# A change to a kernel

A Trainium2 kernel in Tile. Each change is traced through the code before it is run; then its result is given, and at the end why.

## The inputs

From the reference program:

~~~python
D_MODEL = 1024
BATCH = 1
SEQ = 512
DEPTH = 2
EPS = 1e-6
MLA_HEADS = 4
MLA_NOPE = 128
MLA_ROPE = 64
MLA_V = 128
MLA_Q_RANK = 384
MLA_KV_RANK = 256
MLA_ROPE_BASE = 10000.0
Q_BLOCK = 128
GLA_HEADS = 4
GLA_DK = 32
GLA_DV = 64
GLA_GATE_RANK = 16
GLA_GATE_NORM = 16.0
GLA_CHUNK = 64
RET_HEADS = 4
RET_DK = 32
RET_DV = 64
RET_CHUNK = 64
RET_ROPE_BASE = 10000.0
D_MIX = MLA_HEADS * MLA_V + GLA_HEADS * GLA_DV + RET_HEADS * RET_DV
IN_SIZES = (MLA_Q_RANK, MLA_KV_RANK, MLA_ROPE,
            GLA_HEADS * GLA_DK, GLA_HEADS * GLA_DK, GLA_HEADS * GLA_DV, GLA_GATE_RANK, GLA_HEADS * GLA_DV,
            RET_HEADS * RET_DK, RET_HEADS * RET_DK, RET_HEADS * RET_DV, RET_HEADS * RET_DV)
D_IN = sum(IN_SIZES)
D_FF = 2816
CONV_W = 3
DEPTH_2 = 1
HEAD_DIM = 64
BRANCH_WIDTH = D_MODEL // 2
A_GROUPS = ((128, 1), (512, 4), (2048, 16))
A_HEADS = BRANCH_WIDTH // HEAD_DIM
B_HEADS = BRANCH_WIDTH // HEAD_DIM
B_KV_HEADS = B_HEADS // 4
M_HEADS = 4
N_MEM = 256
def setup_inputs(seed=0):
    out = dict(first_inputs(seed))
    for name, value in second_inputs(seed + 1).items():
        if name != "x":
            out[name + "_2"] = value
    return out
def setup_inputs(seed=0):
    import zlib
    import numpy as np
    out = dict(_drawn_inputs(seed))
    spreads = {}
    factors = {'mla_q_norm': 3.836,
     'gla_b_gate': 8.0,
     'gla_out_norm': 7.28,
     'ret_out_norm': 7.267,
     'ffn_norm': 2.8,
     'ffn_conv_b': 3.773,
     'q_norm_2': 8.0,
     'k_norm_2': 8.0,
     'g_mem_2': 4.842}
    for name, (base, spread) in spreads.items():
        noise = np.random.default_rng([zlib.crc32(name.encode()), seed]).standard_normal(out[name].shape)
        drawn = base * np.exp(spread * noise) if base else spread * noise
        out[name] = __import__('jax').numpy.asarray(drawn.astype(out[name].dtype))
    for name, factor in factors.items():
        out[name] = (out[name] * factor).astype(out[name].dtype)
    return out
~~~

## The kernel

This version passes the check below. Parts that the changes do not touch are left out, as marked.

~~~python
import math
from contextlib import ExitStack
import numpy as np
import concourse.bass as bass
import concourse.tile as tile
from concourse import mybir
F32 = mybir.dt.float32
F32R = mybir.dt.float32r
I32 = mybir.dt.int32
AF = mybir.ActivationFunctionType
OP = mybir.AluOpType
AX = mybir.AxisListType.X
PSUM = bass.MemoryType.PSUM
S = 512
D = 1024
EPS = 1e-6
NEG = -1e30
FF = 2816
NP_FF = FF // 128
CHUNKS = ((0, 6), (6, 12), (12, 17), (17, 22))
MASKED = (8, 4, 2, 1, 0)
GBUFS = 43
DBANKS = 3
PACE = dict(
    rank2=11.0,
    rank1=4.0,
    in1=6.0,
    in2=5.0,
    kr2=4.0,
    kr1=9.0,
    gate1=12.5,
    gate2=6.0,
    gla=1.3,
    mix1=1.5,
    mix2=5.0,
    mix3=0.75,
    ret1=2.0,
    ret2=1.0,
    mla=0.9,
    ffn1=5.0,
    ffn2=5.0,
# ... lines 42 to 47 stand in the diff
    com4=1.5,
    com5=1.25,
    op=1.0,
    gqa1=0.88,
    gqa2=1.5,
    cross=2.0,
)
SIZES1 = (384, 256, 64, 128, 128, 256, 16, 256, 128, 128, 256, 256)
OFF1 = [0]
for _s in SIZES1:
    OFF1.append(OFF1[-1] + _s)
(CQ, CKV, KR, GQ, GK, GV, GLR, GG, RQ, RK, RV, RG) = OFF1[:12]
def _span(a, n):
    return list(range(a, a + n))
BQ2 = 4608
MQ2 = BQ2 + 768
GA2 = MQ2 + 512
MG2 = GA2 + 1536
PAIRED = [64 * h + d for i in range(4) for h in (i, i + 4) for d in range(64)]
ROPE64 = _span(0, 16) + _span(32, 16) + _span(16, 16) + _span(48, 16)
SWAP32 = _span(16, 16) + _span(0, 16)
def weight_groups():
    g = []
    for l in range(2):
        k8 = _span(0, D)
        def win(tag, cols):
            g.append(((l, tag), "w_in", l, k8, cols))
# ... lines 75 to 98 left out
        for c, (a, b) in enumerate(CHUNKS):
# ... lines 100 to 113 left out
    def two(tag, name, rows, cols):
        n = len(cols) // 256
        for i in range(n):
            g.append(((2, tag, i), name, 0, rows, cols[256 * i:256 * i + 256]))
    two("km", "w_mem_kv_2", k8, _span(0, 512))
    two("vm", "w_mem_kv_2", k8, _span(512, 512))
    for gi in range(3):
        for j, n in enumerate("qkv"):
            order = ROPE64 if n != "v" else range(64)
            two(f"a{n}{gi}", "w_in_2", k8, [1536 * j + 512 * gi + 64 * h + d for h in range(8) for d in order])
# ... lines 124 to 140 left out
def sub_groups():
    for key, name, l, rows, cols in weight_groups():
        kt = len(rows) // 128
        n = -(-kt * len(cols) // WMAX)
        step = -(-kt // n)
        for k in range(0, kt, step):
            yield key, k, name, l, rows[128 * k:128 * min(k + step, kt)], cols
def group_table():
    table, order, off = {}, [], 0
    for key, k, name, l, rows, cols in sub_groups():
        kt = len(rows) // 128
        assert kt * len(cols) <= WMAX
        order.append((off, k, kt, len(cols)))
        table.setdefault(key, []).append(len(order) - 1)
        off += 128 * kt * len(cols)
    return table, order
def pack_weights(inputs):
    parts = []
    for key, k, name, l, rows, cols in sub_groups():
        w = inputs[name][l][rows][:, cols]
        kt = len(rows) // 128
        parts.append(np.ascontiguousarray(w.reshape(kt, 128, len(cols)).transpose(1, 0, 2)).reshape(-1))
# ... lines 163 to 166 left out
def pack_vecs(inputs):
    cols, where, n = [], {}, 0
    def add(key, v):
        nonlocal n
        t = v.shape[0] // 128
        cols.append(v.reshape(t, 128).T)
# ... lines 173 to 175 left out
        for name, _ in vec_specs():
# ... lines 177 to 183 left out
    return np.ascontiguousarray(np.concatenate(cols, axis=1)), where
def shape_constants():
    f = np.float32
    cols, where, n = [], {}, 0
    def add(key, a):
        nonlocal n
        a = np.ascontiguousarray(np.asarray(a, dtype=f).reshape(128, -1))
        cols.append(a)
# ... lines 192 to 231 left out
    am0 = [np.abs(128 * t + q - (w + k)) <= 64 for t, w in ((0, 0), (1, 64), (3, 256))]
    add("am0", np.where(np.stack(am0, axis=1), 0.0, NEG))
    add("am1", np.where(np.abs(p[:, None] - p[None, :]) <= 64, 0.0, NEG))
    add("am2", np.where(p[:, None] // 32 == p[None, :] // 32, 0.0, NEG))
# ... lines 236 to 239 left out
    add("bc", c.reshape(4, 128, 64).transpose(1, 0, 2))
    add("bs", sn.reshape(4, 128, 64).transpose(1, 0, 2))
    add("sel", (p[:, None] % 32 < 16) & (p[:, None] % 8 == np.arange(512)[None, :] // 64))
    where["block1"] = n1
    return np.concatenate(cols, axis=1), where
class TileList:
    def __init__(self, tiles, per=0):
        self.tiles, self.per = tiles, per
# ... lines 248 to 289 left out
class Prog:
    def __init__(self, tc, ctx, aps, vec_at, cst_at, stop=None):
# ... lines 292 to 295 left out
        pool = lambda name, bufs, **k: ctx.enter_context(tc.tile_pool(name=name, bufs=bufs, **k))
# ... lines 297 to 306 left out
        self.T4 = [slice(t * 128, t * 128 + 128) for t in range(4)]
# ... lines 308 to 317 left out
        nc.scalar.activation(wr, warm, AF.Exp)
        ps = self.bank("warm")
        for _ in range(7):
# ... lines 321 to 326 left out
        self.ident = self.const(self.spool, "ident")
    def const(self, pool, key):
        a, n = self.cst_at[key]
        t = pool.tile([128, n], F32, name="c_" + key)
        self.nc.sync.dma_start(t, self.aps["cst"][:, a:a + n])
        return t
    def vec(self, key, i=0, n=1):
        a, _ = self.vec_at[key]
        return self.vecs[:, a + i:a + i + n]
    def gt(self, name, shape=(128, S), dtype=F32):
        return self.gp.tile(list(shape), dtype, name=name, tag="g", bufs=GBUFS)
# ... lines 338 to 342 left out
    def bank(self, name, shape=(128, S)):
        return self.psd.tile(list(shape), F32, name=name, tag="d", bufs=DBANKS)
    def mbank(self, name, shape=(128, S)):
        return self.psd.tile(list(shape), F32, name=name, tag="m", bufs=8 - DBANKS)
    def load(self, last):
        nc = self.nc
        while self.li <= min(last, len(self.order) - 1):
            off, k, kt, mc = self.order[self.li]
            n = kt * mc
            st = self.wst.tile([128, n], F32, name="wst", tag="wst")
            src = self.aps["w"]
            nc.sync.dma_start(st, bass.AP(tensor=src.tensor, offset=src.offset + off, ap=[[n, 128], [1, n]]))
            self.staged[self.li] = st
            self.li += 1
    def split_weight(self, i):
# ... lines 358 to 369 left out
        nc.scalar.activation(hi, s3, AF.Copy)
# ... lines 371 to 391 left out
        ps = [self.bank("ps") for _ in ws]
# ... lines 393 to 404 left out
        per = 512 // mc
        nb = -(-len(toks) // per)
        ps = [self.bank("pt", (128, per, mc)) for _ in range(nb)]
# ... lines 408 to 418 left out
        for _ in gen:
# ... lines 420 to 433 left out
        for _ in range(3):
# ... lines 435 to 447 left out
        ps = self.mbank("tsq", (128, 4, 128))
# ... lines 449 to 455 left out
        ps = self.mbank("rows", (128, 4, 128))
# ... lines 457 to 485 left out
    def sumsq(self, tiles, gain=None):
# ... lines 487 to 497 left out
    def layer(self, l):
        nc, T4, f, fill = self.nc, self.T4, self.f, self.fill
# ... lines 500 to 510 left out
        self.R, self.Rt = self.rstd(acc, D, "R", wait=PACE["in2"])
# ... lines 512 to 514 left out
        bc = [TileList([self.gt(n, dtype=F32R) for _ in range(4)]) for n in ("bch", "bcl")]
# ... lines 516 to 527 left out
        ps, pg = {}, {}
# ... lines 529 to 575 left out
        nc.scalar.activation(e, z, AF.Tanh, scale=0.5)
# ... lines 577 to 666 left out
    def rope64(self, out, ps, CR, SR, n=128, view=None):
# ... lines 668 to 675 left out
    def gla(self, l, bc):
        nc, c, z, T4, f = self.nc, self.c, self.z, self.T4, self.f
# ... lines 678 to 685 left out
        nc.scalar.activation(ea, ea, AF.Exp, scale=-1.0)
# ... lines 687 to 707 left out
        def factors(li, hs):
# ... lines 709 to 714 left out
            nc.vector.tensor_sub(v(d), v(b), v(b)[:, :, 1:2, 0:1].to_broadcast([128, nb, 2, hs]))
            nc.scalar.activation(v(d)[:, :, 0], v(d)[:, :, 0], AF.Exp, scale=-1.0)
            nc.scalar.activation(v(d)[:, :, 1], v(d)[:, :, 1], AF.Exp)
# ... lines 718 to 723 left out
        nc.scalar.activation(eb, b, AF.Exp)
        kd = self.gt("kd")
        b3 = b.rearrange("p (t i) -> p t i", t=4)
        nc.vector.tensor_sub(kd.rearrange("p (t i) -> p t i", t=4), b3[:, :, 127:].to_broadcast([128, 4, 128]), b3)
        nc.scalar.activation(kd, kd, AF.Exp)
# ... lines 729 to 731 left out
        f(PACE["gate2"])
        states = None
        for li, hs in enumerate(seq):
# ... lines 735 to 737 left out
            if li == 1:
                kps = self.mbank("kps")
# ... lines 740 to 742 left out
                nc.scalar.activation(kdt[:, :384], kps[:, :384], AF.Copy)
# ... lines 744 to 746 left out
            ps = [self.mbank("lv", (128, 4, 64)) for h in range(4)]
# ... lines 748 to 750 left out
            for t in range(4):
                for j0 in range(0, 128, step):
                    c0 = (j0 + off) % 64
                    a = t * 128 + j0
                    for h in range(4):
                        hp = slice(32 * h, 32 * h + 32)
                        nc.tensor.matmul(ps[h][j0:j0 + w, t, c0:c0 + w], ke[hp, a:a + w], qe[hp, a + off:a + off + w],
                                         start=True, stop=True, tile_position=(32 * h, j0))
            f(4 * PACE["gla"])
            for h in range(4):
                if hs == 64:
                    nc.scalar.activation(A[h][:64, :, 64:], ps[h][:64], AF.Copy)
                elif hs >= 16:
                    for j0 in range(0, 128, step):
                        r, cs = slice(j0, j0 + hs), slice(j0 % 64 + hs, j0 % 64 + 2 * hs)
                        nc.scalar.activation(D[h][r, :, cs], ps[h][r, :, cs], AF.Copy)
                else:
                    mi = MASKED.index(hs)
                    mk = c["gmask"][:, mi * 64:mi * 64 + 64].bitcast(I32)
                    nc.vector.copy_predicated(D[h], mk[:, None, :].to_broadcast([128, 4, 64]), ps[h])
            if hs == 0:
                for h in range(4):
                    for r in (slice(0, 64), slice(64, 128)):
                        nc.scalar.activation(A[h][r, :, r], D[h][r], AF.Copy)
        self.mix_out(l, "gg", "gla_out_norm", A, z["gv"], states, qg, bc, 0)
    def states(self, kdt, v, dec):
        nc, c = self.nc, self.c
        st = [None] + [self.gt("st", (128, 256)) for _ in range(3)]
        u = self.mbank("U", (128, 3, 64))
        for t in range(3):
            nc.gpsimd.memset(st[t + 1], 0.0)
            for h in range(4):
                hp = slice(32 * h, 32 * h + 32)
                nc.tensor.matmul(u[hp, t], kdt(t)[:, hp], v[t][:, 64 * h:64 * h + 64], start=True, stop=True)
        for t in range(3):
            for h in range(4):
                hp, cs = slice(32 * h, 32 * h + 32), slice(64 * h, 64 * h + 64)
                if t == 0:
                    nc.vector.tensor_copy(st[1][hp, cs], u[hp, 0])
                else:
                    nc.vector.scalar_tensor_tensor(st[t + 1][hp, cs], st[t][hp, cs], dec(t)[hp], u[hp, t],
                                                   op0=OP.mult, op1=OP.add)
        return st
    def mix_out(self, l, gkey, nkey, A, v, st, qg, bc, b0):
# ... lines 795 to 797 left out
        for tp in range(2):
            o = self.mbank("o", (128, 2, 256))
            first = True
            for j in range(2):
                t = 2 * tp + j
                if t:
                    nc.tensor.matmul(o[:, j], qg[:, t * 128:t * 128 + 128], st[t], start=first, stop=True,
                                     skip_group_check=True)
                    first = False
            for j in range(2):
                t = 2 * tp + j
                for h in range(4):
                    hd = slice(64 * h, 64 * h + 64)
                    for r in (slice(0, 64), slice(64, 128)):
# ... lines 812 to 815 left out
            nc.vector.tensor_reduce(v2[:, 8 * tp:8 * tp + 8], sq.rearrange("p (g d) -> p g d", g=8), AX, OP.add)
            os.append(o)
            f(PACE["mix1"])
        nc.vector.tensor_scalar(v2, v2, 1.0 / 64, EPS, op0=OP.mult, op1=OP.add)
# ... lines 820 to 822 left out
        for tp in range(2):
            y = self.gt("oy", (128, 2, 256))
            g8 = lambda x: x.rearrange("p t (h d) -> p (t h) d", h=4)
            nc.vector.tensor_mul(g8(y), g8(os[tp]), r[:, 8 * tp:8 * tp + 8, None].to_broadcast([128, 8, 64]))
            nc.vector.scalar_tensor_tensor(y, self.z[gkey][tp], 0.5, y, op0=OP.mult, op1=OP.mult)
            ys.append(y)
        f(PACE["mix2"])
        for pr in range(2):
            ps = self.mbank("oT", (128, 4, 128))
            for t in range(4):
                nc.tensor.transpose(ps[:, t, :], ys[t // 2][:, t % 2, 128 * pr:128 * pr + 128], self.ident)
            self.split(bc[0].tiles[b0 + pr], bc[1].tiles[b0 + pr], ps.rearrange("p t i -> p (t i)"),
                       self.vec((l, nkey), pr))
            f(PACE["mix3"])
    def ret(self, l, bc, late, more):
        nc, c, z, T4, f = self.nc, self.c, self.z, self.T4, self.f
# ... lines 839 to 841 left out
        for t in range(3):
            nc.vector.tensor_mul(kd[:, T4[t]].rearrange("p (h d) -> p h d", h=4),
                                 rqk[t][:, 128:].rearrange("p (h d) -> p h d", h=4),
                                 c["rkd"][:, :, None].to_broadcast([128, 4, 32]))
        qk = []
        for i in range(2):
            ps = self.mbank("rT")
# ... lines 849 to 851 left out
            nc.scalar.activation(t, ps, AF.Copy)
# ... lines 853 to 855 left out
        f(PACE["ret1"])
        st = self.states(lambda t: kd[:, T4[t]], z["rv"], lambda t: c["rdec"])
        qd = self.gt("qd")
        nc.vector.tensor_mul(qd.rearrange("p (t i) -> p t i", t=4), rq.rearrange("p (t i) -> p t i", t=4),
                             c["rqd"][:, None, :].to_broadcast([128, 4, 128]))
        A = []
        rd = c["rd"].rearrange("p (h i) -> p h i", h=4)
        ps = [self.mbank("rsc", (128, 4, 128)) for _ in range(4)]
        for t in range(4):
            for h in range(4):
                hp = slice(32 * h, 32 * h + 32)
                nc.tensor.matmul(ps[h][:, t, :], rk[hp, T4[t]], rq[hp, T4[t]], start=True, stop=True)
        for h in range(4):
            a = self.gt("rA", (128, 4, 128))
            nc.vector.tensor_mul(a, ps[h], rd[:, h:h + 1, :].to_broadcast([128, 4, 128]))
            A.append(a)
        f(4 * PACE["ret2"])
# ... lines 873 to 875 left out
        self.mix_out(l, "rg", "ret_out_norm", A, z["rv"], st, qd, bc, 2)
# ... lines 877 to 883 left out
    def mla(self, l, ya):
        nc, c, z, T4, f = self.nc, self.c, self.z, self.T4, self.f
# ... lines 886 to 890 left out
        scale = (128 + 64) ** -0.5
        P, PT, O, ST = {}, {}, {}, {}
        def score(i, u):
            qt, h = u
            nk = 128 * (qt + 1)
            if h == 0:
                ST[qt] = [self.small("sm", (4,)) for _ in range(4)]
            mx, ng, l1, _ = ST[qt]
            s = self.mbank("s")
# ... lines 900 to 905 left out
            nc.vector.tensor_tensor_reduce(p[:, :nk], s[:, :nk], c["causal"][:, 512 - nk:], 1.0, -3e38,
                                           OP.add, OP.max, mx[:, h:h + 1])
            nc.vector.tensor_scalar(ng[:, h:h + 1], mx[:, h:h + 1], -scale, None, op0=OP.mult)
            nc.scalar.activation(p[:, :nk], p[:, :nk], AF.Exp, bias=ng[:, h:h + 1], scale=scale,
                                 accum_out=l1[:, h:h + 1])
        def turn(i, u):
            qt, h = u
            nk = 128 * (qt + 1)
            pp = self.mbank("pp")
            for kt in range(qt + 1):
                nc.tensor.transpose(pp[:, T4[kt]], P[u][:, T4[kt]], self.ident)
            PT[u] = self.gt("pt")
            nc.scalar.activation(PT[u][:, :nk], pp[:, :nk], AF.Copy)
        def value(i, u):
            qt, h = u
            if h == 0:
                O[qt] = self.mbank("o", (128, 4, 128))
            for kt in range(qt + 1):
                nc.tensor.matmul(O[qt][:, h, :], PT[u][:, T4[kt]], v[kt][:, T4[h]], start=kt == 0, stop=kt == qt)
        def close(i, u):
# ... lines 926 to 932 left out
            nc.vector.tensor_mul(on, O[qt], rl[:, :, None].to_broadcast([128, 4, 128]))
# ... lines 934 to 936 left out
            nc.vector.tensor_scalar(ss, ss, 1.0 / 128, EPS, op0=OP.mult, op1=OP.add)
            tt = self.rsqrt(ss, "mr", (4,))
            nc.vector.tensor_mul(on, on, tt[:, :, None].to_broadcast([128, 4, 128]))
# ... lines 940 to 944 left out
        def turn_out(qt):
            yt = self.mbank("yt", (128, 4, 128))
# ... lines 947 to 950 left out
        self.skew(units, ((0, score), (2, turn), (3, value), (3, close), (6, put)), PACE["mla"])
# ... lines 952 to 958 left out
    def ffn(self, l):
# ... lines 960 to 965 left out
        for ci, (a, b) in enumerate(CHUNKS):
            fh = [self.gt("fh", dtype=F32R) for _ in range(b - a)]
            fl = [self.gt("fl", dtype=F32R) for _ in range(b - a)]
            for m in range(a, b):
                g = self.up_pair(l, m, R_at, fh[m - a], fl[m - a])
                if m == 0:
                    self.fill.add("up", g)
                    self.fill.credit = 0.0
                    self.f(PACE["ffn1"])
                    R_at["R"], _ = self.rstd(acc, D, "R", wait=PACE["ffn2"])
# ... lines 976 to 988 left out
    def up_pair(self, l, m, R_at, fh, fl):
        nc = self.nc
        ps = {}
# ... lines 992 to 995 left out
        ap = self.cst1.tile([128, S + 2], F32, name="apad", tag="apad", bufs=2)
# ... lines 997 to 999 left out
        nc.vector.tensor_scalar(cv, ap[:, 2:], self.vec((l, "ffn_conv_w2"), m), self.vec((l, "ffn_conv_b"), m),
                                op0=OP.mult, op1=OP.add)
        nc.vector.scalar_tensor_tensor(cv, ap[:, 1:S + 1], self.vec((l, "ffn_conv_w1"), m), cv,
                                       op0=OP.mult, op1=OP.add)
        nc.vector.scalar_tensor_tensor(cv, ap[:, 0:S], self.vec((l, "ffn_conv_w0"), m), cv,
                                       op0=OP.mult, op1=OP.add)
        nc.scalar.activation(cv, cv, AF.Silu)
        nc.vector.tensor_mul(cv, cv, R)
        nc.vector.tensor_mul(cv, cv, ps[1])
        self.split(fh, fl, cv)
    def run(self):
        nc, tc = self.nc, self.tc
        with tc.tile_pool(name="c1", bufs=1) as c1:
            self.cst1 = c1
            self.c = {k: self.const(c1, k) for k in self.cst_at["block1"] if k not in ("ident", "c64", "s64")}
            for l in range(2):
                self.layer(l)
                if self.stop == (l, "mix"):
                    break
                self.ffn(l)
                if self.stop == (l, "ffn"):
                    break
        if self.stop:
            nc.sync.dma_start(self.aps["out"].rearrange("t (k p) -> p k t", p=128), self.x)
            return
        with tc.tile_pool(name="c2", bufs=1) as c2:
            self.cst1 = c2
# ... lines 1027 to 1033 stand in the diff
        nc.vector.tensor_scalar(self.hb, self.vec("b_merge_2", 0, 24), 0.5, None, op0=OP.mult)
        self.z = {}
        self.norm2()
        for gi in range(3):
            fill.add(f"a{gi}", self.window_dense(gi))
        fill.add("b", self.gqa_dense())
        fill.add("ga", self.gate2("ga"))
        fill.add("mq", self.cross_dense())
        fill.add("gb", self.gate2("gb"))
        og, st = [], []
        self.stats = self.cst1.tile([128, 3, 4, 16], F32, name="stats")
# ... lines 1045 to 1051 stand in the diff
        fill.need("ga")
        opa = self.operand("ga", oa)
        merged = [self.gp.tile([128, 4, S], F32, name="mg", tag="g4", bufs=2) for _ in range(2)]
        self.merged = [merged[m // 4][:, m % 4] for m in range(8)]
        for i in range(4):
            fill.add(("br", 0, i), self.branch(0, i, opa))
        fill.add("gm", self.gate2("gm"))
        ob = self.gqa()
        fill.need("gb")
        opb = self.operand("gb", ob)
        for i in range(4):
            fill.add(("br", 1, i), self.branch(1, i, opb))
        fill.need("mq")
        om = self.cross()
        fill.need("gm")
        opm = self.operand("gm", om)
        for i in range(4):
            fill.add(("br", 2, i), self.branch(2, i, opm))
            if i == 1:
                fill.add("res", self.residual())
        fill.need()
        self.finish()
    def memory(self):
        nc = self.nc
        mt = [self.gt("mt", (128, 2, 256)) for _ in range(4)]
# ... lines 1077 to 1079 left out
        mh, ml = (self.gp.tile([128, 8, 256], F32R, name=n, tag="g4", bufs=2) for n in ("mh", "ml"))
        for k in range(8):
            self.split(mh[:, k], ml[:, k], mk[k], self.vec("g_mem_2", k))
# ... lines 1083 to 1086 left out
        def gen():
            for i in range(2):
                def ev(m, ps):
                    nc.vector.tensor_mul(km[i][:, m], ps[:, :256], R[:, :256])
                yield from self.dense((2, "km", i), mh, ml, 8, ev, n=256)
            for i in range(2):
                def ev(t, ps):
                    nc.scalar.activation(self.vm[t][:, 256 * i:256 * i + 256], ps, AF.Copy, scale=Rt[:, t:t + 1])
                yield from self.dense_tok((2, "vm", i), mh, ml, 8, ev, self.T4[:2])
        self.fill.add("mem", gen())
    def norm2(self):
# ... lines 1098 to 1104 left out
        f(PACE["pre1"])
        s1 = self.tok_sums(self.sumsq(xs), 1)
        f(PACE["pre2"])
        s2 = self.tok_sums(self.sumsq(xs, lambda k: self.vec("final_norm", k)), 1)
        nc.vector.tensor_scalar(s1, s1, 1.0 / D, EPS, op0=OP.mult, op1=OP.add)
# ... lines 1110 to 1112 left out
        nc.vector.tensor_scalar(s2, s2, 1.0 / D, EPS, op0=OP.mult, op1=OP.add)
# ... lines 1114 to 1116 left out
        self.Rt = self.cst1.tile([128, 4], F32, name="Rt2")
        nc.vector.tensor_copy(self.Rt, r2.rearrange("p t g -> p (t g)"))
        self.R = self.cst1.tile([128, S], F32, name="R2")
        nc.scalar.activation(self.R, self.rows(r2), AF.Copy)
# ... lines 1121 to 1124 left out
        nc.scalar.activation(R1, self.rows(r1), AF.Copy)
        for k in range(8):
            nc.vector.scalar_tensor_tensor(xs[k], xs[k], self.vec("final_norm", k), R1, op0=OP.mult, op1=OP.mult)
    def window_dense(self, gi):
        nc, T4, z = self.nc, self.T4, self.z
        r = (1, 4, 16)[gi]
# ... lines 1131 to 1133 left out
        for n, dst in (("q", q), ("k", k)):
            for i in range(2):
                def ev(m, ps):
                    self.rope64(dst[2 * i + m], ps, self.CR, self.SR, view=(flat, perm) if gi else None)
                yield from self.dense((2, f"a{n}{gi}", i), self.xh, self.xl, 8, ev)
        v = [self.gt("av") for _ in range(4)]
        vo = []
        if gi == 0:
            for i in range(2):
                def ev(t, ps):
                    nc.scalar.activation(v[t][:, 256 * i:256 * i + 256], ps, AF.Copy, scale=self.Rt[:, t:t + 1])
                yield from self.dense_tok((2, f"av{gi}", i), self.xh, self.xl, 8, ev, T4)
# ... lines 1146 to 1149 left out
        else:
            def turned(pr, vt):
                def go():
                    pv = self.mbank("pv")
                    for t in range(4):
                        nc.tensor.transpose(pv[:, T4[t]], vt[:, T4[t]], self.ident)
                    nc.scalar.activation(v[pr], pv, AF.Copy)
                return go
            for i in range(2):
# ... lines 1159 to 1162 left out
                yield from self.dense((2, f"av{gi}", i), self.xh, self.xl, 8, ev)
        z[f"a{gi}"] = q, k, v, vo
    def window(self, gi):
        nc, c, T4 = self.nc, self.c, self.T4
        scale = 64 ** -0.5
        q, k, v, vo = self.z[f"a{gi}"]
        if gi < 2:
            og = self.gp.tile([128, 4, S], F32, name="og", tag="g4", bufs=2)
            og = [og[:, i] for i in range(4)]
        else:
            og = [self.gt("og") for _ in range(4)]
        st = self.stats[:, 0] if gi == 0 else self.cst1.tile([128, 4, 16], F32, name="stat", tag="stat", bufs=2)
        mx, sm = st[:, :, :8], st[:, :, 8:]
        PP, PT, O = {}, {}, {}
        half = (slice(0, 64), slice(64, 128))
        if gi == 0:
            wins = [(0, (v[0], v[1])), (64, (vo[0], vo[1])), (192, (vo[1], vo[2])), (256, (v[2], v[3]))]
            am = c["am0"].rearrange("p (t k) -> p t k", t=3)
            units = [(pr, t2) for pr in range(4) for t2 in range(2)]
        else:
            units = [(pr, 0) for pr in range(4)]
        def score(i, u):
            pr, t2 = u
            ng = self.small("ang", (2, 4))
            ps = [self.mbank("as") for _ in range(2)]
            pp = PP[u] = [self.gt("ap") for _ in range(2)]
            if gi == 0:
                win = lambda x: x.rearrange("p (j k) -> p j k", j=2)
                for j in range(2):
                    t = 2 * t2 + j
                    for s, hp in enumerate(half):
                        w0 = wins[t][0]
                        nc.tensor.matmul(win(ps[s])[:, j, :], q[pr][hp, T4[t]], k[pr][hp, w0:w0 + 256],
                                         start=True, stop=True)
                for s in range(2):
                    h = 2 * pr + s
                    for j in range(2):
                        t = 2 * t2 + j
                        nc.vector.tensor_tensor_reduce(win(pp[s])[:, j, :], win(ps[s])[:, j, :],
                                                       am[:, (0, 1, 1, 2)[t], :], 1.0, -3e38,
                                                       OP.add, OP.max, mx[:, t, h:h + 1])
                    nc.vector.tensor_scalar(ng[:, s, :2], mx[:, 2 * t2:2 * t2 + 2, h], -scale, None, op0=OP.mult)
                    for j in range(2):
                        t = 2 * t2 + j
                        nc.scalar.activation(win(pp[s])[:, j, :], win(pp[s])[:, j, :], AF.Exp,
                                             bias=ng[:, s, j:j + 1], scale=scale, accum_out=sm[:, t, h:h + 1])
            else:
                four = lambda x: x.rearrange("p (t k) -> p t k", t=4)
                for t in range(4):
                    for s, hp in enumerate(half):
                        nc.tensor.matmul(ps[s][:, T4[t]], q[pr][hp, T4[t]], k[pr][hp, T4[t]], start=True, stop=True)
                for s in range(2):
                    h = 2 * pr + s
                    nc.vector.tensor_add(four(pp[s]), four(ps[s]),
                                         c[f"am{gi}"][:, None, :].to_broadcast([128, 4, 128]))
                    nc.vector.reduce_max(mx[:, :, h], four(pp[s]), axis=AX)
                    nc.vector.tensor_scalar(ng[:, s], mx[:, :, h], -scale, None, op0=OP.mult)
                    for t in range(4):
                        nc.scalar.activation(pp[s][:, T4[t]], pp[s][:, T4[t]], AF.Exp, bias=ng[:, s, t:t + 1],
                                             scale=scale, accum_out=sm[:, t, h:h + 1])
        def turn(i, u):
            PT[u] = []
            for s in range(2):
                pq = self.mbank("aq")
                for j in range(4):
                    nc.tensor.transpose(pq[:, T4[j]], PP[u][s][:, T4[j]], self.ident)
                pt = self.gt("apt")
                nc.scalar.activation(pt, pq, AF.Copy)
                PT[u].append(pt)
        def value(i, u):
            pr, t2 = u
            if t2 == 0:
                O[pr] = self.mbank("ao")
            o = O[pr]
            if gi == 0:
                for j in range(2):
                    t = 2 * t2 + j
                    for kt in range(2):
                        for s, hp in enumerate(half):
                            h = 2 * pr + s
                            nc.tensor.matmul(o[hp, T4[t]], wins[t][1][kt][:, 64 * h:64 * h + 64],
                                             PT[u][s][:, T4[2 * j + kt]], start=kt == 0, stop=kt == 1)
            else:
                for t in range(4):
                    for s, hp in enumerate(half):
                        a = 128 * t + 64 * s
                        nc.tensor.matmul(o[hp, T4[t]], v[pr][:, a:a + 64], PT[u][s][:, T4[t]], start=True, stop=True)
            if gi or t2 == 1:
# ... lines 1251 to 1256 stand in the diff
        return x if gi == 0 else x.rearrange("p (r i) -> p r i", r=4 if gi == 1 else 16)
    def combine(self, og, st):
        nc, T4, f = self.nc, self.T4, self.f
        scale = 64 ** -0.5
        for gi in (1, 2):
            ps = self.mbank("ct", (16, 512))
            for t in range(4):
                nc.tensor.transpose(ps[:, T4[t]], st[gi][:, t, :], self.ident)
            r = self.gt("crow")[:16]
            nc.scalar.activation(self.natural(r, gi), self.tiled(ps, gi), AF.Copy)
            f(PACE["com1"])
            pb = self.mbank("cb", (128, 4, 16))
            for t in range(4):
                nc.tensor.transpose(pb[:, t, :], r[:, T4[t]], self.ident[:16, :16])
            nc.scalar.activation(self.stats[:, gi], pb, AF.Copy)
            f(PACE["com1"])
        M, L = self.stats[:, :, :, :8], self.stats[:, :, :, 8:]
        F = self.gt("cF", (128, 4, 4, 32))
        nc.gpsimd.memset(F, 0.0)
        E, W = (self.gt(n, (128, 4, 4, 8))[:, :3] for n in ("cE", "cW"))
        mx = self.small("cmx", (4, 8))
        nc.vector.tensor_max(mx, M[:, 0], M[:, 1])
        nc.vector.tensor_max(mx, mx, M[:, 2])
        nc.vector.tensor_sub(E, M, mx[:, None].to_broadcast([128, 3, 4, 8]))
        nc.scalar.activation(E, E, AF.Exp, scale=scale)
        f(PACE["com2"])
# ... lines 1283 to 1287 left out
        nc.vector.tensor_mul(E, E, den[:, None].to_broadcast([128, 3, 4, 8]))
# ... lines 1289 to 1294 left out
        f(PACE["com3"])
        ps = self.mbank("cf", (128, 4, 128))
# ... lines 1297 to 1299 left out
        nc.scalar.activation(fr, ps.rearrange("p t i -> p (t i)"), AF.Copy)
        f(PACE["com4"])
        for pr in range(4):
            for gi in range(3):
                ps = self.mbank("cw")
                r = slice(32 * gi, 32 * gi + 16)
                nc.tensor.matmul(ps, self.sel[r, T4[pr]], fr[r], start=True, stop=True)
                nc.vector.tensor_mul(og[gi][pr], og[gi][pr], ps)
                f(PACE["com5"])
            nc.gpsimd.tensor_add(og[0][pr], og[0][pr], og[1][pr])
            nc.gpsimd.tensor_add(og[0][pr], og[0][pr], og[2][pr])
        return og[0]
# ... lines 1312 to 1320 left out
    def operand(self, key, o):
        nc = self.nc
        res = [], []
        for i in range(4):
# ... lines 1325 to 1330 left out
            self.f(PACE["op"])
        return TileList(res[0]), TileList(res[1])
    def branch(self, j, i, op):
        nc = self.nc
        gates = []
        def ev(m, ps):
# ... lines 1337 to 1339 left out
            nc.scalar.activation(z, z, AF.Tanh, scale=0.5, bias=self.hb[:, n:n + 1])
            gates.append(z)
        yield from self.dense((2, "mg", j, i), self.xh, self.xl, 8, ev)
        def ev(m, ps):
            t = self.merged[2 * i + m]
            z = gates[m]
            nc.vector.scalar_tensor_tensor(t if j == 0 else z, z, 1.0, ps, op0=OP.add, op1=OP.mult)
# ... lines 1347 to 1349 left out
    def gqa_dense(self):
        nc, c, T4 = self.nc, self.c, self.T4
# ... lines 1352 to 1355 left out
        for j in range(2):
            tc_, ts_ = (self.cst1.tile([128, 4, 64], F32, name=f"bt{j}{n}") for n in "cs")
            for t, key, g in ((tc_, "bc", 2 * j), (ts_, "bs", 2 * j + 1)):
                nc.vector.tensor_mul(t, c[key].rearrange("p (t d) -> p t d", t=4),
                                     gn[:, g:g + 1].to_broadcast([128, 4, 64]))
            tabs.append((tc_, ts_))
        def normed(z, tab, out, t0, nt, nh):
# ... lines 1363 to 1365 left out
            nc.vector.tensor_reduce(ss, sq.rearrange("p (g d) -> p g d", g=8), AX, OP.add)
            nc.vector.tensor_scalar(ss, ss, 1.0 / 64, EPS, op0=OP.mult, op1=OP.add)
            r = self.rsqrt(ss, "br", (8,))
            def turn():
                z8 = z.rearrange("p t (h d) -> p (t h) d", d=64)
                nc.vector.tensor_mul(z8, z8, r[:, :, None].to_broadcast([128, 8, 64]))
                ts = slice(t0, t0 + nt)
                four = lambda x: x.rearrange("p t (h d) -> p t h d", h=nh)
                nc.gpsimd.tensor_mul(four(out), four(z), tab[0][:, ts, None, :].to_broadcast([128, nt, nh, 64]))
                q4 = sq.rearrange("p (t h d) -> p t h d", t=nt, h=nh)
                for a in range(0, 64, 32):
                    for x in range(a, a + 32, 16):
                        y = 2 * a + 16 - x
                        nc.vector.tensor_mul(q4[:, :, :, x:x + 16], four(z)[:, :, :, y:y + 16],
                                             tab[1][:, ts, None, x:x + 16].to_broadcast([128, nt, nh, 16]))
# ... lines 1381 to 1383 left out
        for i in range(2):
            z = [self.gt("bz", (128, 2, 256)) for _ in range(2)]
            def ev(t, ps):
                nc.scalar.activation(z[t // 2][:, t % 2], ps, AF.Copy, scale=self.Rt[:, t:t + 1])
# ... lines 1388 to 1393 left out
        def ev(t, ps):
            nc.scalar.activation(zk[:, t], ps[:, :128], AF.Copy, scale=self.Rt[:, t:t + 1])
            nc.scalar.activation(v[:, t], ps[:, 128:], AF.Copy, scale=self.Rt[:, t:t + 1])
# ... lines 1397 to 1400 left out
        def doubled():
            for s in range(2):
                nc.gpsimd.tensor_copy(kd[s], k[:, :, None, 64 * s:64 * s + 64].to_broadcast([128, 4, 2, 64]))
        def keys():
            for s in range(2):
                pk = self.mbank("bkp")
# ... lines 1407 to 1411 left out
        def queries(u):
            qT[u] = [self.gt("bqT", dtype=F32R) for _ in range(2)]
            pb = self.mbank("bqp")
# ... lines 1415 to 1421 left out
    def gqa(self):
        nc, T4, f = self.nc, self.T4, self.f
# ... lines 1424 to 1426 left out
        scale = 64 ** -0.5
        res = []
        ST, P, PT = {}, {}, {}
        def score(i, u):
            pr, s, t = u
            if t == 0:
                ST[pr, s] = self.small("bmx", (4,)), self.small("bl", (4,))
            mx, l = ST[pr, s]
            ps = self.mbank("bs")
            nc.tensor.matmul(ps, qT[pr][s][:, T4[t]], kh[s], start=True, stop=False)
            nc.tensor.matmul(ps, qT[pr][s][:, T4[t]], kl[s], start=False, stop=True)
            nc.vector.reduce_max(mx[:, t:t + 1], ps, axis=AX)
            nc.vector.tensor_scalar(mx[:, t:t + 1], mx[:, t:t + 1], -scale, None, op0=OP.mult)
            p = P[u] = self.gt("bp")
            nc.scalar.activation(p, ps, AF.Exp, bias=mx[:, t:t + 1], scale=scale, accum_out=l[:, t:t + 1])
            nc.vector.reciprocal(l[:, t:t + 1], l[:, t:t + 1])
            nc.vector.tensor_scalar(p, p, l[:, t:t + 1], None, op0=OP.mult)
        def turn(i, u):
            pr, s, kt = u
            pq = self.mbank("bpq")
            for t in range(4):
                nc.tensor.transpose(pq[:, T4[t]], P[pr, s, t][:, T4[kt]], self.ident)
            PT[u] = self.gt("bpt")
            nc.scalar.activation(PT[u], pq, AF.Copy)
        def value(i, u):
            pr, s, kt = u
            if (s, kt) != (1, 3):
                return
            o = self.mbank("bo")
            for j in range(4):
                for w in range(2):
                    hp = slice(64 * w, 64 * w + 64)
                    nc.tensor.matmul(o[hp], v[:, j, hp], PT[pr, w, j], start=j == 0, stop=j == 3)
            ob = self.gt("ob")
            nc.scalar.activation(ob, o, AF.Copy)
# ... lines 1462 to 1465 left out
        units = [(pr, s, t) for pr in range(4) for s in range(2) for t in range(4)]
        self.skew(units, ((0, ahead), (0, score), (5, turn), (6, value)), PACE["gqa2"])
# ... lines 1468 to 1477 left out
    def cross(self):
        nc, T4 = self.nc, self.T4
# ... lines 1480 to 1486 left out
        scale = 128 ** -0.5
        res = []
        P, PT, O = {}, {}, {}
        def score(i, u):
            h, t2 = u
            ps = self.mbank("ms", (128, 2, 256))
# ... lines 1493 to 1495 left out
            mx, l = self.small("mmx", (2,)), self.small("mml", (2,))
            nc.vector.reduce_max(mx, ps, axis=AX)
            nc.vector.tensor_scalar(mx, mx, -scale, None, op0=OP.mult)
            p = P[u] = self.gt("mp", (128, 2, 256))
            for j in range(2):
                nc.scalar.activation(p[:, j, :], ps[:, j, :], AF.Exp, bias=mx[:, j:j + 1], scale=scale,
                                     accum_out=l[:, j:j + 1])
            nc.vector.reciprocal(l, l)
            nc.vector.tensor_mul(p, p, l[:, :, None].to_broadcast([128, 2, 256]))
        def turn(i, u):
            h, kt = u
            pq = self.mbank("mpq")
# ... lines 1508 to 1511 left out
        def value(i, u):
            h, kt = u
            if kt == 0:
                O[h] = self.mbank("mo")
            vh, vl = (x[:, T4[h]] for x in vm[kt])
            self.mm3(O[h], vh, vl, *PT[u], kt == 0, kt == 1)
            if kt == 1:
                om = self.gt("om")
                nc.scalar.activation(om, O[h], AF.Copy)
                res.append(om)
        units = [(h, t2) for h in range(4) for t2 in range(2)]
        self.skew(units, ((0, score), (3, turn), (4, value)), PACE["cross"])
        return res
    def residual(self):
        nc = self.nc
        self.xt = self.x.rearrange("p (a b) s -> p a (b s)", b=2).rearrange("p a (t c) -> p a t c", t=4)
        for kp in range(4):
            ps = [self.mbank("xT", (128, 2, 2, 128)) for _ in range(2)]
# ... lines 1530 to 1532 left out
            for j in range(2):
                nc.scalar.activation(self.xt[:, kp, 2 * j:2 * j + 2], ps[j].rearrange("p t b c -> p t (b c)"), AF.Copy)
            yield 0.9
    def finish(self):
        nc, T4 = self.nc, self.T4
# ... lines 1538 to 1552 left out
        ps = [self.bank("ps") for _ in range(3)] + [self.mbank("po")]
# ... lines 1554 to 1561 left out
        for t in range(4):
            ps = self.mbank("po")
# ... lines 1564 to 1569 left out
            nc.vector.tensor_reduce(v, ss[:, t], AX, OP.add)
            nc.vector.tensor_scalar(v, v, 1.0 / D, EPS, op0=OP.mult, op1=OP.add)
            r = self.rsqrt(v, "ort", (1,))
            for c in (1, 0):
                o = y[t, c].rearrange("p (a b) -> p a b", a=2)
                nc.vector.scalar_tensor_tensor(o, o, r, self.xt[:, 2 * c:2 * c + 2, t], op0=OP.mult, op1=OP.add)
# ... lines 1576 to 1608 left out
~~~

## The check

Each version is built for the chip and then run in the instruction-level simulator with its race detector on. The run must end, and the outputs must be finite and agree with the reference within bounds. A version can fail by a data race, a semaphore race, a deadlock, NaN or inf, wrong values, a read of memory that it has not written, or a refusal by the build. The simulator fills memory that was never written with NaN and refuses most reads of bytes that still belong to an earlier tile. Tile gives a tile its slot at its first write; tiles of one tag take their slots in the order in which the code first writes them, while other ready work may be reordered; a deadlock over slots is found when the kernel is built. The race detector takes semaphore waits and drains, with what follows from them, as order. Queue order serves between TensorE's matmuls and transposes, except in the row-tile case below; on another engine it does not order a compute instruction's write after an earlier compute instruction's read, whatever the distance. It also counts as data races, when nothing orders them, two engines on one PSUM bank and 32-partition quadrant, reads included; two matmuls from different row tiles of one tiling mode into one bank and quadrant; and two Pool instructions in which different Q7 cores both read or both write the same 16 partitions, the cores being counted from each operand's start partition. A wait on an engine's compute instruction covers its earlier compute instructions. Most reads of SBUF or PSUM bytes last written under another tensor's name are refused, padding included.

## Change 1, to the kernel above

~~~diff
--- before.py
+++ after.py
@@ -42,6 +42,8 @@
     pre1=6.0,
     pre2=7.5,
     win=4.76,
+    blk1=2.5,
+    blk2=3.0,
     com1=1.0,
     com2=1.5,
     com3=3.0,
@@ -1027,7 +1029,7 @@
             self.block2()
     def block2(self):
         nc, fill = self.nc, self.fill
-        self.c = {k: self.const(self.cst1, k) for k in ("am0", "am1", "am2", "bc", "bs")}
+        self.c = {k: self.const(self.cst1, k) for k in ("am0", "am1", "bc", "bs")}
         self.sel = self.cst1.tile([128, 512], F32R, name="selr")
         nc.scalar.activation(self.sel, self.gtab("sel"), AF.Copy)
         self.hb = self.cst1.tile([128, 24], F32, name="hb")
@@ -1045,7 +1047,7 @@
         for gi in range(3):
             fill.need(f"a{gi}")
             fill.settle()
-            o, ml = self.window(gi)
+            o, ml = self.window(gi) if gi < 2 else self.window_blocks()
             og.append(o)
             st.append(ml)
         oa = self.combine(og, st)
@@ -1251,6 +1253,48 @@
                 nc.scalar.activation(self.natural(og[pr], gi), self.tiled(o, gi), AF.Copy)
         self.skew(units, ((0, score), (2, turn), (3, value)), PACE["win"])
         return og, st
+    def window_blocks(self):
+        nc, T4, f = self.nc, self.T4, self.f
+        scale = 64 ** -0.5
+        q, k, v, _ = self.z["a2"]
+        st = self.cst1.tile([128, 4, 16], F32, name="stat", tag="stat", bufs=2)
+        og = [self.gt("og") for _ in range(4)]
+        half = (slice(0, 64), slice(64, 128))
+        ps = [self.mbank("as", (128, 4, 4, 32)) for _ in range(2)]
+        for pr in range(4):
+            for t in range(4):
+                for b in range(4):
+                    cols = slice(128 * t + 32 * b, 128 * t + 32 * b + 32)
+                    for s, hp in enumerate(half):
+                        nc.tensor.matmul(ps[s][32 * b:32 * b + 32, pr, t], q[pr][hp, cols], k[pr][hp, cols],
+                                         start=True, stop=True, tile_position=(64 * s, 32 * b))
+            f(PACE["blk1"])
+        pt = []
+        for s in range(2):
+            mx, sm = (st[:, :, 8 * w + s:8 * w + s + 7:2].rearrange("p t r -> p r t") for w in range(2))
+            nc.vector.tensor_reduce(mx, ps[s], AX, OP.max)
+            p = self.gt("ap", (128, 4, 4, 32))
+            nc.vector.tensor_sub(p, ps[s], mx[:, :, :, None].to_broadcast([128, 4, 4, 32]))
+            nc.scalar.activation(p, p, AF.Exp, scale=scale)
+            nc.vector.tensor_reduce(sm, p, AX, OP.add)
+            t = self.gt("apt", (128, 4, 4, 32))
+            nc.vector.transpose(t.rearrange("p r t k -> p (r t k)"), p.rearrange("p r t k -> p (r t k)"))
+            pt.append(t)
+            f(PACE["blk2"])
+        f(PACE["blk2"])
+        o = [self.mbank("ao", (128, 4, 4, 32)) for _ in range(4)]
+        for pr in range(4):
+            for t in range(4):
+                for b in range(4):
+                    r = slice(32 * b, 32 * b + 32)
+                    for s, hp in enumerate(half):
+                        a = 128 * t + 64 * s
+                        nc.tensor.matmul(o[b][hp, pr, t], v[pr][r, a:a + 64], pt[s][r, pr, t], start=True, stop=True,
+                                         tile_position=(32 * b, 64 * s))
+            for b in range(4):
+                nc.scalar.activation(self.natural(og[pr], 2)[:, b::4], o[b][:, pr], AF.Copy)
+            f(PACE["blk1"])
+        return og, st
     def natural(self, x, gi):
         return x if gi == 0 else x.rearrange("p (i r) -> p r i", r=4 if gi == 1 else 16)
     def tiled(self, x, gi):
~~~

### Trace

1. The hunks.
- Hunk 1 adds `blk1` and `blk2` to `PACE`, read through `f(...)`.
- Hunk 2 drops the load of `c_am2` into `cst1`.
- Hunk 3 sends `gi == 2` to `window_blocks()`.
- Hunk 4 adds `window_blocks`: `st` (tag "stat", bufs 2), `og`, `p`, `t` (tag "g", 43 slots), two "as" and four "ao" banks (tag "m", `8 - DBANKS` = 5 slots), 32-column tiled matmuls, VectorE reductions, a VectorE transpose, ScalarE copies.

2. Is `am2` still read? The printed reader is `c[f"am{gi}"]` in `window`, now reached with gi = 1 only. One constant DMA goes, with its readers' waits.

3. Is the block structure that of the mask? `am2` passes where `p // 32` is equal for query and key, so each 128-token tile holds four independent 32×32 blocks. `cols = slice(128 * t + 32 * b, ... + 32)` runs 0:32 for (t, b) = (0, 0), 160:192 for (1, 1), 480:512 for (3, 3). The same `cols` serves q and k, which gives exactly the diagonal blocks. Masked entries contributed exp of about -1e30·scale = 0 before, so max and sum keep their values.

4. Score matmuls. `ps[s]` is (128, 4, 4, 32) fp32: 512 × 4 B = 2 KiB, one bank. `q[pr][hp, cols]` is K = 64, M = 32, the moving operand N = 32, the output `ps[s][32b:32b+32, pr, t]`. The Trainium skill, "TensorE: Matmul & The Clock Gate", requires the row position to match the operands' start partition and the column position the output's. Here `(64 * s, 32 * b)` matches `hp` starting at 0 or 64 and the output starting at 32b. Do two row tiles share a bank? s = 0 writes `ps[0]`, s = 1 writes `ps[1]`; within a bank all writes come from one row tile. Every matmul has `start=True, stop=True`, so later clears of written-bits touch only finished groups, and data stays. Sixteen (pr, t) pairs × four b fill each bank wholly.

5. Statistics slices. s = 0, w = 0: `0:7:2` gives columns 0, 2, 4, 6; s = 0, w = 1: `8:15:2`; s = 1, w = 0: `1:8:2`; s = 1, w = 1: `9:16:2` gives 9, 11, 13, 15. Column 2r + s is head `h = 2 * pr + s`, as in `window`. After `"p t r -> p r t"` the shape is (128, pr, t), matching `ps[s]` reduced along its last axis. All 16 columns of `st` are written under "stat" before `combine` transposes `st[gi][:, t, :]`. The partition is 32b + query, the same position inside tile t as before. `st` takes the second "stat" slot, as `window(2)` did.

6. Softmax. `tensor_sub(p, ps[s], mx...)` takes one PSUM input and one SBUF input. Exp with `scale=scale` of (score − max) equals the old exp(scale·score − scale·max). Only VectorE reads `ps[s]`, after TensorE's writes, and Tile places those waits. `mx` is the raw maximum, which `combine` scales itself in `activation(E, E, AF.Exp, scale=scale)`.

7. VectorE transpose. The Trainium skill, "VectorE: DVE Perf Modes", states that this transpose goes to SBUF and works on independent 32×32 blocks. The views are (128, 512), both multiples of 32. Block (b, pr, t) holds query on the partition and key on the free axis; afterwards partition 32b + key holds the 32 queries. That is the moving operand needed, and it starts on the partitions of `v[pr][r, ...]`.

8. Value matmuls. `v[pr]` is `pv`, with tokens on partitions and column 128t + feature, so `v[pr][r, a:a + 64]` with `a = 128 * t + 64 * s` is keys 32b..32b+31 of tile t for head s. K = 32, M = 64, N = 32. `(32 * b, 64 * s)` matches `r` and `hp`. Last trip: partitions 96:128, columns 448:512, output `o[3][64:128, 3, 3]`. Different row tiles b write different banks `o[b]`; the two s are column tiles of one row tile on disjoint quadrants. Earlier tenants of a slot are ordered by the release waits. `gla` prints `tile_position=(32 * h, j0)` with h up to 3, and the skill page of step 4 lists 0/32/64/96 as the positions.

9. Output mapping. `natural(x, 2)` is `"p (i r) -> p r i"` with r = 16, shape (128, 16, 32). In tiled order token index = 32·r + i = 128t + 32b + i, so r = 4t + b. `[:, b::4]` selects r = b, b+4, b+8, b+12, that is t = 0..3, shape (128, 4, 32), equal to `o[b][:, pr]`. The four b cover r = 0..15, so `og[pr]` is wholly written before `combine` multiplies it.

10. ScalarE reads `o[b][:, pr]`, then TensorE writes `o[b][hp, pr + 1, t]`: other columns, same bank and quadrants. The Trainium skill, "PSUM — Partial Sum Buffer", warns that a different address in one bank × quadrant still collides. Both accesses go through one pool tile outside any critical section, and Tile serialises same-bank pairs of two engines within a tile. The writes of pr + 1 therefore follow the copies of pr by semaphore, and each copy follows the matmuls of its pr. This costs time only.

11. Tag "m" slots. `ps[0]`, `ps[1]` stay live over the score loop with four `f(PACE["blk1"])` calls; they are last read by `tensor_sub` before any `o[b]` is written. Then `o[0..3]` hold four of five slots from the pr = 0 trip to the pr = 3 copies, with `f(PACE["blk1"])` in between. Fill work there may take "m" banks (`gqa_dense` has "bkp", "bqp"). One slot remains. A bank written and copied out within one fill step frees itself without anything from `window_blocks`, so successive ones rotate through that slot. A cycle needs two fill banks live together or one held open across the o writes. The lines of `f`, `settle` and the tails of `keys` and `queries` are left out. The printed `turned.go` allocates, writes and copies in one call, and `fill.settle()` runs just before. Banks of `window(1)` are all copied out before its return.

12. Tag "g" slots. New live tiles: `og` 4 (first written at the end), `p` 2, `t` 2, each 2 KiB like the default (128, 512). `window(2)` held up to four "ap" and four "apt" tiles plus `og`. The direct demand falls; the changed pacing moves fill tiles by an amount the printed lines do not fix. SBUF use shrinks by `c_am2`.

13. Weighing. Indices, statistics columns and token order agree with the old path, and every slice of a new tile is written before it is read. No printed line gives a fault. Residual risks are the single free "m" slot during the value loop and the builder's handling of the fp32 transpose view and strided `st` outputs. The riskiest new access is the TensorE write of `o[b][hp, pr + 1, t]` beside ScalarE's read of `o[b][:, pr]`, ordered because both lie in one `self.mbank("ao", ...)` tile; the row-tile conflict is closed by `o = [... for _ in range(4)]`, one bank per b. The version is expected to pass.

Verdict before the run: it passes the check (chance of passing: 77 in 100).

### Result

The version passed the check.

## Why change 1 passed

A near version failed with a data race:

~~~text
PsumBankConflict: PSUM bank conflict (core 0): PE WRITE(ao_13401) and the earlier PE WRITE(ao_13401) both use PSUM bank 5, partitions 0-31, and nothing orders them: the earlier instruction is PE instruction #8015 and engine PE is only synchronized with PE instructions through #8013. PSUM collision: two Tensor Engine matmuls from different row tiles (stationary operands at SBUF partitions 32 and 0, tiling mode 32x64) write the same PSUM bank quadrant (partitions 0-63 and 0-63) without ordering. The PE array runs different row tiles of one tiling mode concurrently; on trn2 this is NRT error 1004 (PSUM_COLLISION) at 4 or more fp32 columns per matmul and silently wrong sums at 1-2 columns.
[cut]
~~~

From that version to this one:

~~~diff
--- before.py
+++ after.py
@@ -1283,17 +1283,16 @@
             f(PACE["blk2"])
         f(PACE["blk2"])
-        o = [self.mbank("ao") for _ in range(4)]
-        for t in range(4):
-            for j in range(4):
+        o = [self.mbank("ao", (128, 4, 4, 32)) for _ in range(4)]
+        for pr in range(4):
+            for t in range(4):
                 for b in range(4):
-                    pr = (b + j) % 4
-                    r, cols = slice(32 * b, 32 * b + 32), slice(128 * t + 32 * b, 128 * t + 32 * b + 32)
+                    r = slice(32 * b, 32 * b + 32)
                     for s, hp in enumerate(half):
                         a = 128 * t + 64 * s
-                        nc.tensor.matmul(o[pr][hp, cols], v[pr][r, a:a + 64], pt[s][r, pr, t], start=True, stop=True,
+                        nc.tensor.matmul(o[b][hp, pr, t], v[pr][r, a:a + 64], pt[s][r, pr, t], start=True, stop=True,
                                          tile_position=(32 * b, 64 * s))
+            for b in range(4):
+                nc.scalar.activation(self.natural(og[pr], 2)[:, b::4], o[b][:, pr], AF.Copy)
             f(PACE["blk1"])
-        for pr in range(4):
-            nc.scalar.activation(self.natural(og[pr], 2), self.tiled(o[pr], 2), AF.Copy)
         return og, st
     def natural(self, x, gi):
~~~

The weakest place is the value matmul loop. Its stationary operand `v[pr][r, a:a + 64]` starts at partition 32b, so each `b` is a different row tile. The deciding rule comes from the message: matmuls from different row tiles of one tiling mode that write one PSUM bank quadrant need ordering. The message gives error 1004 from 4 fp32 columns per matmul, and these matmuls write 32.

The near version wrote `o[pr][hp, cols]` with `pr = (b + j) % 4`, so the bank followed `pr`. Within one j the four row tiles used four banks. At j = 1, b = 0 has pr = 1, the bank that b = 1 wrote at j = 0. That fits the message: stationary operands at partitions 32 and 0, mode 32x64, output partitions 0-63 (s = 0), tile `ao_13401`. It is likely that pair; the message gives no loop indices.

The passing version writes `o[b][hp, pr, t]`, so each of the four "ao" banks only ever receives row tile b. The two s are column tiles on partitions 0-63 and 64-127. The score loop obeys the same rule through `ps[s]`, one bank per row tile. Behaviour on the chip: not run.

The trace in hindsight. Step 8 decided it: "Different row tiles b write different banks `o[b]`", exactly the property the near version lacked. Step 4 closed the same risk for `ps[s]`. No step that bears on the verdict was found false. Step 12's count of four "ap" tiles in `window(2)` is not supported by the printed lines: `turn` trails `score` by two units of two tiles each, which gives six if `skew`, whose body is left out, runs the stages in their listed order. Steps 11 and 12 rested on left-out lines (`f`, `settle`, the tails of `keys` and `queries`). The pass settles that one free "m" slot and the 43 "g" slots sufficed in this build. It also settles the doubts of step 13 for the build and the simulator: the fp32 `nc.vector.transpose` views and the strided `st` outputs were accepted and gave right values. Step 10's ordering of ScalarE copies against later matmuls in `o[b]` raised no conflict.

To carry over. When a change packs small matmuls with `tile_position`, list for each PSUM tile the start partitions of the stationary operands that write it over all loop trips: a bank quadrant written by two row tiles of one tiling mode is not ordered by the TensorE queue. Indexing the bank by the row tile closes this; rotating the bank index between trips does not.
